# A change to a kernel

A Trainium2 kernel in raw Bass. Each change is traced through the code before it is run; then its result is given, and at the end why.

## The inputs

From the reference program:

~~~python
D_MODEL = 1024
BATCH = 1
SEQ = 512
DEPTH = 1
DEC_BATCH = 8
DEC_SEQ = 4
PAST_LEN = 1024
PAGE_SIZE = 128
NSA_HEADS = 8
NSA_KV = 2
HEAD_DIM = 64
NSA_GROUP = NSA_HEADS // NSA_KV
NSA_W = NSA_HEADS * HEAD_DIM
CMP_STRIDE = 16
CMP_LEN = 2 * CMP_STRIDE
CMP_HID = 128
SEL_BLK = 64
SEL_TOPK = 16
WINDOW = 512
Q_BLOCK = 64
ROPE_THETA = 500000.0
ROPE_DIM = HEAD_DIM // 4
HG_HEADS = 4
HG_DK = 128
HG_DV = 128
HG_W = HG_HEADS * HG_DV
HG_CHUNK = 32
MIX_W = NSA_W + HG_W
MEM_LEN = 256
CA_HEADS = 4
CA_HD = D_MODEL // CA_HEADS
FFN_HID = -(-8 * D_MODEL // (3 * 256)) * 256
IN_SIZES = [NSA_W, 3 * NSA_HEADS] + [NSA_KV * HEAD_DIM] * 6 + [HG_W] * 4
N_IN = sum(IN_SIZES)
EPS = 1e-6
FORCE_SCORE = 1e4
NEG = -1e30
kernel_name = "hymba_nsa_hgrn2_decoder_step"
~~~

The reference program's inputs, by name, type and shape:

~~~text
x_prompt: float32 [1, 512, 1024]
x_sample: float32 [8, 4, 1024]
cache_cmp_k: float32 [1, 80, 128, 2, 64]
cache_cmp_v: float32 [1, 80, 128, 2, 64]
cache_sel_k: float32 [1, 80, 128, 2, 64]
cache_sel_v: float32 [1, 80, 128, 2, 64]
cache_win_k: float32 [1, 8, 512, 2, 64]
cache_win_v: float32 [1, 8, 512, 2, 64]
state_hgrn: float32 [1, 8, 4, 128, 128]
cache_mem_k: float32 [1, 8, 256, 4, 256]
cache_mem_v: float32 [1, 8, 256, 4, 256]
page_table: int32 [8, 8]
mem_prompt: float32 [1, 256, 1024]
norm_mix: float32 [1, 1024]
w_in: float32 [1, 1024, 3352]
cmp_pe_k: float32 [1, 32, 64]
cmp_w1_k: float32 [1, 2048, 128]
cmp_w2_k: float32 [1, 128, 64]
cmp_pe_v: float32 [1, 32, 64]
cmp_w1_v: float32 [1, 2048, 128]
cmp_w2_v: float32 [1, 128, 64]
nsa_out_norm: float32 [1, 512]
hg_lb_logits: float32 [2, 512]
hg_out_norm: float32 [1, 512]
w_out: float32 [1, 1024, 1024]
norm_ca: float32 [1, 1024]
norm_mem: float32 [1, 1024]
ca_wq: float32 [1, 1024, 1024]
ca_wk: float32 [1, 1024, 1024]
ca_wv: float32 [1, 1024, 1024]
ca_wo: float32 [1, 1024, 1024]
norm_ffn: float32 [1, 1024]
ffn_w_gate: float32 [1, 1024, 2816]
ffn_w_up: float32 [1, 1024, 2816]
ffn_w_down: float32 [1, 2816, 1024]
final_norm: float32 [1024]
~~~

## The kernel

This version passes the check below. Parts that the changes do not touch are left out, as marked.

~~~python
from contextlib import ExitStack
import numpy as np
import concourse.bass as bass
from concourse import mybir
F32 = mybir.dt.float32
F32R = mybir.dt.float32r
I32 = mybir.dt.int32
ALU = mybir.AluOpType
ACT = mybir.ActivationFunctionType
AX = mybir.AxisListType.X
P = 128
DM = 1024
KT = DM // P
SEQ = 512
DB, DS = 8, 4
NSMP = DB * DS
TOK = SEQ + NSMP
HALF = TOK // 2
QT = SEQ // P
# ... lines 20 to 22 left out
NH, NG, HD = 8, 2, 64
NR = NH // NG
GW = NG * HD
# ... lines 26 to 28 left out
WIN = 512
CHID = 128
HH, HK = 4, 128
MEM = 256
# ... lines 33 to 37 left out
SCALE = HD ** -0.5
CSCALE = CD ** -0.5
CSEG = PAST // STR
NCB = CSEG - 1
PSEG = SEQ // STR
NPB = PSEG - 1
# ... lines 44 to 51 stand in the diff
    f = np.float32
    rows = np.arange(P)
    parts = {}
    parts["ident"] = np.eye(P)
    parts["causal"] = np.where(rows[None, :] <= rows[:, None], 0.0, NEG)
    t = np.arange(QT)[None, :, None] * P + rows[:, None, None]
# ... lines 58 to 84 left out
    parts["page_row"] = rows[:, None] % PROWS
    parts["bsel"] = (rows[:, None] // DS == np.arange(DB)[None, :])
    at, cols = {}, []
    n = 0
    for k, v in parts.items():
        at[k] = (n, v.shape[1])
# ... lines 91 to 96 stand in the diff
    def item(*n):
        ring.append(n)
    def chunk(*n):
        chunks.append(n)
    def used(*n):
        last[n] = len(ring) - 1
    def half(*n, key=None):
# ... lines 104 to 116 left out
    for c in ("cmp", "sel", "win", "gate", "q0", "q1"):
# ... lines 118 to 123 left out
        else:
            half(c, 0, key=(c, "p"))
        if c == "q0":
            item("gateT")
    for s in range(2):
        item("kT", s)
# ... lines 130 to 152 stand in the diff
            item("PTc", n // 8)
        item("PT", n)
        if n + 2 < len(heads):
            item("S", n + 2)
    for rd in range(2):
        item("sms", rd)
# ... lines 159 to 170 left out
        half(c, 1, key=(c, "s"))
# ... lines 172 to 217 left out
    for n in range(4):
        item("ffd", 2 * n)
        item("ffd", 2 * n + 1)
        for k in range(3):
            chunk("ffd", n, k)
            for m in range(2):
                half("ffd", n, k, m, key=("ffd", 2 * n + m) if k == 2 else None)
# ... lines 225 to 247 stand in the diff
        def sem(name):
            if name not in sems:
                sems[name] = ctx.enter_context(nc.semaphore(name))
            return sems[name]
        base = {}
        def sb(name, cols):
            base[name] = nc.sbuf_base
            return ctx.enter_context(nc.sbuf_tensor(name, [P, cols], F32))
        RS = [ctx.enter_context(nc.psum_tensor(f"ring{k}", [P, 1024], F32)) for k in range(3)]
        HOLD = ctx.enter_context(nc.psum_tensor("hold", [P, 1024], F32))
        psum_full = sem("psum_full")
        psum_free = [sem(f"psum_free{k}") for k in range(3)]
        hold_full, hold_free = sem("hold_full"), sem("hold_free")
        X = sb("x_res", KT * TOK)[:, :].rearrange("p (k t) -> p k t", k=KT)
        H = sb("h_norm", KT * TOK)[:, :].rearrange("p (k t) -> p k t", k=KT)
        MX = sb("mix", KT * TOK)[:, :].rearrange("p (k t) -> p k t", k=KT)
        W = sb("w_ring", WRING * WSLOT)[:, :].rearrange("p (s n) -> p s n", s=WRING)
        CST = sb("cst", sum(n for _, n in cat.values()))
        GV = sb("vectors", ROWV)
# ... lines 267 to 278 left out
        A = sb("arena", ARENA)
        top = {}
        def take(phase, n, first=None):
            at = top.get(phase, 0) if first is None else first
            top[phase] = at + n
            assert top[phase] <= ARENA, (phase, top[phase])
            return A[:, at:at + n]
# ... lines 286 to 290 left out
        qT = take("nsa", NR * TOK).rearrange("p (r t) -> p r t", r=NR)
        qrT = take("nsa", NR * TOK).rearrange("p (r t) -> p r t", r=NR)
        kT = take("nsa", 2 * TOK).rearrange("p (s t) -> p s t", s=2)
        vtok = take("nsa", 5 * 2 * GW).rearrange("p (t s d) -> p t s d", t=5, s=2)
        qbd = take("nsa", 512).rearrange("p (k n) -> p k n", k=2)
        gates = take("nsa", 5 * 24).rearrange("p (t n) -> p t n", t=5)
# ... lines 297 to 307 stand in the diff
        T0 = top["nsa"]
        qtok = take("nsa", 5 * NSAW, T0).rearrange("p (t n) -> p t n", t=5)
# ... lines 310 to 319 stand in the diff
        cS = take("nsa", 64)
        cPn = take("nsa", 64)
        sPT = take("nsa", 1024)
        mPT = take("nsa", 896)
        oacc = take("nsa", 384 + 128 + 64)
# ... lines 325 to 357 left out
        MNH, MNL = [rounded(n, base["arena"] + 4 * at, 2048).rearrange("p (k n) -> p k n", k=KT)
# ... lines 359 to 361 left out
        cb, smx, snm = small[:, 0:2], small[:, 2:6], small[:, 6:10]
# ... lines 363 to 373 left out
        def wsl(name):
            n = chunks[name]
            return W[:, n % WRING, :], wload[n % WRING], 16 * (n // WRING + 1)
        wload = [sem(f"weights_in{k}") for k in range(WRING)]
        rgather = [sem(f"raw_gathered{k}") for k in range(RAWS)]
# ... lines 379 to 384 stand in the diff
            n = raws[name]
            lst = list(raws)
            c = sum(gathered_tile(lst[m]) == gathered_tile(name) for m in range(n % RAWS, n + 1, RAWS))
            return (rgather if gathered_tile(name) else rload)[n % RAWS], 16 * c
        def raw_free(e, n):
            if n < RAWS:
# ... lines 391 to 426 left out
        class SplitsLo:
            def __init__(self, e, ops, first):
                self.e, self.ops, self.x = e, ops, first
            def upto(self, x):
                while self.x <= x:
                    w, kk, cols, _, _ = split_view(list(splits)[self.x])
# ... lines 433 to 438 left out
        def full(e, key):
            e.wait_ge(psum_full, ring[key] + 1)
        def evac(e, key):
            e.wait_ge(psum_free[ring[key] % 3], ring[key] // 3 + 1)
        def slot(key):
            return RS[ring[key] % 3]
        def freed(key):
            return psum_free[ring[key] % 3]
        block = ctx.enter_context(nc.Block())
        @block.tensor
        def _(pe):
            mm, tr = nc.tensor.matmul, nc.tensor.transpose
            def open_item(key):
                i = ring[key]
                if i >= 3:
                    pe.wait_ge(psum_free[i % 3], i // 3)
                return RS[i % 3]
            def open_hold(key):
                if hold[key]:
                    pe.wait_ge(hold_free, hold[key])
                return HOLD
# ... lines 460 to 564 left out
            def cmp_transpose(kv, n):
                s, c = raw_count(("c", kv, n))
                pe.wait_ge(s, c)
                raw = RAW[:, raws[("c", kv, n)] % RAWS, :]
                rows = P if n < 8 else SEQ // 8
                ps = open_item(("xk", kv, n))
                for j in range(8):
                    last = tr(ps[:, j * rows:(j + 1) * rows], raw[0:rows, j * GW:(j + 1) * GW],
                              ident[0:rows, 0:rows])
                    if j < 7:
# ... lines 575 to 601 stand in the diff
                        last = mm(o, w2[:, 0, :], h[:, :, g, :], start=True, stop=True)
                    else:
                        for b in range(cnt):
                            last = mm(ps[0:nb, b * GW + g * HD:b * GW + (g + 1) * HD], h[:, b, g, :], w2[:, 1, :],
                                      start=True, stop=True)
                last.then_inc(psum_full, 1)
            def compressed_scores():
                evac(pe, ("qT", 1, NR - 1))
                evac(pe, ("qT", 1, NR - 2))
                evac(pe, ("qT", 1, NR - 3))
                evac(pe, ("kvc", 0, 2))
                ps = open_item(("pcs",))
                for r in range(NR):
                    for i in range(QT):
                        for g in range(NG):
                            at = g * 512 + (r * QT + i) * NPB
                            last = mm(ps[:, at:at + NPB], qT[g * HD:(g + 1) * HD, r, i * P:(i + 1) * P],
# ... lines 619 to 646 stand in the diff
                    pe.wait_ge(sem("q0_copied"), 1)
                if r == 0 and i == 0:
                    pe.wait_ge(sem("q_padded"), g + 1)
                ps = open_item(("S", n))
                for s in range(2):
                    last = mm(ps[:, s * 512:s * 512 + (i + 1) * P], (qrT if g else qr0)[:, r, i * P:(i + 1) * P],
# ... lines 653 to 663 left out
            def weigh(n):
# ... lines 665 to 673 left out
                   start=True, stop=True)
                for s in range(2):
                    for k in range(i + 1):
                        at = (s * (i + 1) + k) * P
                        last = mm(o[:, 1 + s], PTb[:, n % 2, at:at + P], vtok[:, k, s, g * HD:(g + 1) * HD],
                                  start=(k == 0), stop=(k == i))
# ... lines 680 to 686 stand in the diff
                if n % 8 == 0:
                    ps = open_item(("PTc", i))
                    pe.wait_ge(sem("cmp_probs"), 1)
                    for hh in range(NH):
                        last = tr(ps[0:NPB, hh * P:(hh + 1) * P],
# ... lines 692 to 709 left out
            for rd in range(2):
# ... lines 711 to 720 left out
                mm(ps[:, 0:64], cst("gsum"), cPn, start=True, stop=True).then_inc(psum_full, 1)
                for kind, tiles, hk in (("sk", 8, "Ss"), ("wk", 4, "Sw")):
# ... lines 723 to 733 left out
                    last.then_inc(hold_full, 1)
# ... lines 735 to 750 left out
                for br, kind, tiles in ((1, "sv", 8), (2, "wv", 4)):
                    for b in range(4):
# ... lines 753 to 755 left out
                        rows = slice(32 * b, 32 * b + 32)
# ... lines 757 to 767 left out
                last.then_inc(hold_full, 1)
# ... lines 769 to 951 left out
            for b in range(DB):
# ... lines 953 to 961 left out
                last.then_inc(hold_full if b == DB - 1 else sem("cross_values_used"), 1)
            ps = open_item(("csO",))
            pe.wait_ge(hold_free, hold[("cO",)] + 1)
# ... lines 965 to 992 left out
        class Steps:
            def __init__(self, e, name):
                self.e, self.s, self.n = e, sem(name), 0
            def __call__(self, ins):
                ins.then_inc(self.s, 1)
# ... lines 998 to 1003 left out
        def p4(ps, cols=256):
            return ps[:, 0:4 * cols].rearrange("p (t n) -> p t n", t=4)
        @block.scalar
        def _(act):
            fn = nc.scalar.activation
            step = Steps(act, "act_step")
            COPY, EXP = ACT.Copy, ACT.Exp
            def copy_out(key, out_, in_):
                full(act, key)
                fn(out_, in_, COPY).then_inc(freed(key), 1)
            rms_count = [0]
            def rsqrt(y, m):
# ... lines 1016 to 1018 left out
                fn(y, y, EXP, scale=-0.5).then_inc(sem("rsqrt_guess"), 1)
            split_next = [0]
            def split_to(x):
                while split_next[0] <= x:
# ... lines 1023 to 1026 left out
                    fn(half_of(WH, y, kk, cols), w, COPY).then_inc(sem("weights_hi"), 1)
                    split_next[0] += 1
            def normalized_hi(n):
                for k in range(KT):
                    act.wait_ge(sem("normed_raw"), KT * n + k + 1)
                    fn(OPH[:, k, :], NTS[n][:, k % 2, :], COPY).then_inc(sem("normed_hi"), 1)
# ... lines 1033 to 1041 left out
            for name, dst in (("cmp", None), ("sel", 0), ("win", 1)):
# ... lines 1043 to 1046 left out
                if dst is None:
                    fn(ckcv[:, 0:QT, :], p4(slot(kp)), COPY).then_inc(freed(kp), 1)
                    split_to(x + 3)
                    copy_out(ks_, ckcv[0:NSMP, QT, :], slot(ks_)[0:NSMP, 0:256])
                else:
                    step(fn(ksw[:, 0:QT, dst, :], p4(slot(kp))[:, :, 0:GW], COPY))
                    fn(vtok[:, 0:QT, dst, :], p4(slot(kp))[:, :, GW:256], COPY).then_inc(freed(kp), 1)
# ... lines 1054 to 1056 left out
                    fn(vtok[0:NSMP, QT, dst, :], slot(ks_)[0:NSMP, GW:256], COPY).then_inc(freed(ks_), 1)
            copy_out(("gate", "p"), two(gateT[0:24, :]), halves(slot(("gate", "p")))[0:24])
            split_to(splits[("q0", 1)])
            for n in range(2):
# ... lines 1061 to 1068 left out
                if n == 0:
                    key = ("gateT",)
                    full(act, key)
                    step(fn(gates[:, 0:QT, :], p4(slot(key), 24), EXP, scale=-1.0))
                    fn(gates[0:NSMP, QT, :], slot(key)[0:NSMP, QT * 24:(QT + 1) * 24], EXP,
                       scale=-1.0).then_inc(freed(key), 1)
            for s in range(2):
                copy_out(("kT", s), kT[:, s, :], slot(("kT", s))[:, 0:TOK])
# ... lines 1077 to 1086 stand in the diff
                cnt, nb = (4, NCB) if g4 < 2 else (1, NPB)
                if kv == 0:
                    copy_out(key, kcT[:, 4 * g4:4 * g4 + cnt, 0:nb],
                             slot(key)[:, 0:cnt * nb].rearrange("p (b n) -> p b n", b=cnt))
# ... lines 1091 to 1127 stand in the diff
                act.wait_ge(sem("row_max"), n + 1)
                ps, L = slot(("S", n)), (i + 1) * P
                for s in range(2):
                    at = (g * NR + r) * 3 + 1 + s
                    ins = fn(Pb[:, n % 2, s * 512:s * 512 + L], ps[:, s * 512:s * 512 + L], EXP,
                             bias=snm[:, 2 * (n % 2) + s:2 * (n % 2) + s + 1], scale=SCALE,
                             accum_out=DEN[:, i, at:at + 1])
                    if s:
                        ins.then_inc(freed(("S", n)), 1)
# ... lines 1137 to 1148 left out
            for rd in range(2):
# ... lines 1150 to 1167 left out
                fn(mPT[:, 384:896], slot(key)[:, 384:896], COPY).then_inc(freed(key), 1)
# ... lines 1169 to 1188 left out
            fn(lb, lb, EXP).then_inc(sem("lb_exp"), 1)
# ... lines 1190 to 1192 left out
            for h in range(HH):
                key = ("hf", h)
                full(act, key)
                fn(two(hK[:, h, :]), halves(slot(key)), EXP, scale=-1.0).then_inc(freed(key), 1)
# ... lines 1197 to 1201 left out
            for h in range(HH):
                key = ("hg", h)
                full(act, key)
                fn(two(hG[:, h, :]), halves(slot(key)), EXP, scale=-1.0).then_inc(sem("out_gate_exp"), 1)
                split_to(splits[("hg", 0, 0)] + h + 2)
            def mixed_hi(k):
                fn(OPH[:, k, :], MX[:, k, :], COPY).then_inc(sem("mixed_hi"), 1)
# ... lines 1209 to 1211 left out
            def decays(h):
# ... lines 1213 to 1216 left out
                fn(E0, hB[:, h, :], EXP).then_inc(sem("decay_exp"), 1)
                act.wait_ge(sem("k_decay_in"), h + 1)
                fn(kdec, kdec, EXP).then_inc(sem("k_decay_exp"), 1)
            decays(0)
            for h in range(HH):
# ... lines 1222 to 1224 left out
                fn(kltok[0:NSMP, QT, :], slot(key)[0:NSMP, 512:640], COPY).then_inc(freed(key), 1)
                for L in range(1, len(LEVELS)):
# ... lines 1227 to 1231 left out
                    fn(LE[:, x % 2, 0:w], LD[:, x % 2, 0:w], EXP, scale=-1.0).then_inc(sem("level_exp"), 1)
# ... lines 1233 to 1253 left out
            for k in range(KT):
                act.wait_ge(sem("mem_raw"), k + 1)
                fn(MNH[:, k, :], mnT[:, k, :], COPY).then_inc(sem("mem_hi"), 1)
# ... lines 1257 to 1275 left out
            def cross_exps(i):
                key = ("cS", i)
                act.wait_ge(sem("cross_max"), i + 1)
                for h in range(CH):
                    x = 4 * (i % 2) + h
                    ins = fn(xP[:, i % 2, h * MEM:(h + 1) * MEM], slot(key)[:, h * MEM:(h + 1) * MEM], EXP,
# ... lines 1282 to 1302 left out
            for b2 in range(2):
                ins = fn(yPT[:, :, b2::2, 16 * b2:16 * b2 + 16],
# ... lines 1305 to 1314 left out
            for h in range(CH):
                ins = fn(MX[:, 2 * h:2 * h + 2, SEQ:TOK].rearrange("p k (b t) -> p k b t", b=DB),
# ... lines 1317 to 1320 left out
            ins.then_inc(freed(key), 1)
            evac(act, key)
            act.wait_ge(hold_free, len(hold))
            for i in range(QT):
                evac(act, ("cO", i))
            for k in range(KT):
                fn(OPH[:, k, :], MX[:, k, :], COPY).then_inc(sem("crossed_hi"), 1)
# ... lines 1328 to 1335 left out
            for n in range(FT // 2):
                for m in range(2):
# ... lines 1338 to 1342 left out
                    fn(two(ftmp[:, m, :]), halves(slot(key)), EXP, scale=-1.0).then_inc(sem("gate_exp"), 1)
                    split_to(F0 + 4 * n + m + 2)
                for m in range(2):
# ... lines 1346 to 1348 left out
                    fn(HIDH[:, j, :], htmp, COPY).then_inc(sem("hidden_hi"), 1)
# ... lines 1350 to 1357 left out
        def _(dve):
            v = nc.vector
            tt_, ts, stt, cp = v.tensor_tensor, v.tensor_scalar, v.scalar_tensor_tensor, v.tensor_copy
            step = Steps(dve, "dve_step")
# ... lines 1362 to 1373 left out
            def inverse_rms(key, n, width, scratch):
                full(dve, key)
                if n == TOK:
                    ts(two(MEAN[:, :]), halves(slot(key)), 1.0 / width, EPS, ALU.mult, ALU.add).then_inc(freed(key), 1)
                else:
                    ts(MEAN[:, 0:n], slot(key)[:, 0:n], 1.0 / width, EPS, ALU.mult, ALU.add).then_inc(freed(key), 1)
# ... lines 1380 to 1438 left out
            for rot in range(2):
                for r in range(NR):
                    evac(dve, ("qT", rot, r))
                src = qrT if rot else qT
                for g in range(NG):
                    for r in range(NR):
                        gs = slice(g * HD, (g + 1) * HD)
# ... lines 1446 to 1459 stand in the diff
                dve.wait_ge(sem("gelu_exp"), n + 1)
# ... lines 1461 to 1468 stand in the diff
            c4 = cP.rearrange("p (g r n) -> p g r n", g=NG, r=NR)
            ps4 = slot(key)[:, :].rearrange("p (g n) -> p g n", g=2)[:, :, 0:496].rearrange("p g (r n) -> p g r n", r=NR)
            for g in range(NG):
                ins = tt_(c4[:, g], ps4[:, g], bc(cst("cadd"), 1, NR), ALU.add)
                if g:
                    ins.then_inc(freed(key), 1)
# ... lines 1475 to 1479 left out
            tt_(c3, c3, bc(pmx, 2, NPB), ALU.subtract).then_inc(sem("pcs_in"), 1)
            dve.wait_ge(sem("pcs_exp"), 1)
# ... lines 1482 to 1485 left out
            ts(den, den, 1e-20, None, ALU.max).then_inc(sem("cmp_probs"), 1)
# ... lines 1487 to 1489 left out
            def row_max(n):
# ... lines 1491 to 1500 left out
                ts(snm[:, 2 * (n % 2):2 * (n % 2) + 2], mx, -SCALE, None, ALU.mult).then_inc(sem("row_max"), 1)
            def mix_branches(i, g):
                dve.wait_ge(hold_full, hold[("o", i, g)] + 1)
# ... lines 1504 to 1506 left out
                tt_(osum.rearrange("p (n d) -> p n d", n=12), HOLD[:, 0:768].rearrange("p (n d) -> p n d", n=12),
                    bc(rc12, 2, HD), ALU.mult).then_inc(hold_free, 1)
                dve.wait_ge(hold_free, hold[("o", i, g)] + 1)
# ... lines 1510 to 1519 left out
            for rd in range(2):
# ... lines 1521 to 1527 left out
                tt_(wS[:, 512:544], ps[:, 96:128], cst(f"snew{rd}"), ALU.add).then_inc(freed(key), 1)
                step(v.tensor_reduce(smx1[:, 0:1], cS[:, 0:NCB], AX, ALU.max))
                ts(snm1[:, 0:1], smx1[:, 0:1], -SCALE, None, ALU.mult).then_inc(sem("smp_cmp_in"), 1)
                dve.wait_ge(sem("smp_cmp_exp"), rd + 1)
                step(v.reciprocal(coef[:, 0:1], sden[:, 0:1]))
                ts(cPn, cPn, coef[:, 0:1], None, ALU.mult).then_inc(sem("smp_cmp"), 1)
                key = ("imp", rd)
                full(dve, key)
                v.tensor_reduce(imp, slot(key)[:, 0:64].rearrange("p (j c) -> p j c", c=4), AX,
                                ALU.add).then_inc(freed(key), 1)
# ... lines 1538 to 1542 left out
                dve.wait_ge(hold_full, hold[("Ss", rd)] + 1)
                for q in range(2):
                    ins = tt_(sS[:, q * 512:(q + 1) * 512].rearrange("p (j k e) -> p j k e", j=4, k=16),
                              HOLD[:, q * 512:(q + 1) * 512].rearrange("p (j k e) -> p j k e", j=4, k=16),
                              bc(drop, 2, 8).unsqueeze(1).broadcast_to([P, 4, 16, 8]), ALU.add)
                    if q:
                        ins.then_inc(hold_free, 1)
                        dve.wait_ge(hold_free, hold[("Ss", rd)] + 1)
# ... lines 1551 to 1553 left out
                ts(snm1[:, 1:2], smx1[:, 1:2], -SCALE, None, ALU.mult).then_inc(sem("smp_sel_in"), 1)
                dve.wait_ge(hold_full, hold[("Sw", rd)] + 1)
                cp(wS[:, 0:512], HOLD[:, 0:512]).then_inc(hold_free, 1)
                dve.wait_ge(hold_free, hold[("Sw", rd)] + 1)
# ... lines 1558 to 1560 left out
                ts(snm1[:, 2:3], smx1[:, 2:3], -SCALE, None, ALU.mult).then_inc(sem("smp_win_in"), 1)
# ... lines 1562 to 1567 left out
                dve.wait_ge(hold_full, hold[("PV", rd)] + 1)
                acc = oacc[:, 0:384].rearrange("p (b d) -> p b d", b=3)
                tt_(acc, HOLD[:, 0:384].rearrange("p (b d) -> p b d", b=3), bc(coef[:, 0:3], 2, P),
                    ALU.mult).then_inc(hold_free, 1)
                dve.wait_ge(hold_free, hold[("PV", rd)] + 1)
# ... lines 1573 to 1577 left out
                stt(o3, o2[:, HD:P], cst("isg")[:, 1:2], o2[:, 0:HD], ALU.mult, ALU.add).then_inc(sem("smp_o"), 1)
# ... lines 1579 to 1647 left out
            for h in range(HH):
# ... lines 1649 to 1659 left out
                for c in range(1, QT):
                    ins = stt(Sst[:, c, :], Sst[:, c - 1, :], E0[:, c * P + P - 1:c * P + P],
# ... lines 1662 to 1676 left out
                for L in range(len(LEVELS)):
# ... lines 1678 to 1706 left out
                    tt_(Atmp[:, 0:SEQ // 2].rearrange("p (c n) -> p c n", c=QT),
                        slot(key)[:, 0:SEQ // 2].rearrange("p (c n) -> p c n", c=QT), bc(m, 1, QT),
                        ALU.mult).then_inc(freed(key), 1)
# ... lines 1710 to 1720 left out
                stt(MX[:, 4 + h, :], slot(key)[:, 0:TOK], GV[:, V_HG + h:V_HG + h + 1], RSTD[:, :], ALU.mult,
                    ALU.mult).then_inc(freed(key), 1)
# ... lines 1723 to 1727 left out
            def residual(name, n_norm):
                norm_of[0] = n_norm
                for m in range(KT):
                    key = (name, m)
                    full(dve, key)
                    tt_(two(X[:, m, :]), two(X[:, m, :]), halves(slot(key)), ALU.add).then_inc(freed(key), 1)
# ... lines 1734 to 1747 left out
            for k in range(KT):
                dve.wait_ge(sem("mem_hi"), k + 1)
                ins = tt_(MNL[:, k, :], mnT[:, k, :], MNH[:, k, :].bitcast(F32), ALU.subtract)
            ins.then_inc(sem("mem_normed"), 1)
            normalize_split(1)
            for i in range(QT):
# ... lines 1754 to 1759 left out
                ts(xnm[:, x], xmx[:, x], -CSCALE, None, ALU.mult).then_inc(sem("cross_max"), 1)
# ... lines 1761 to 1773 left out
            dve.wait_ge(hold_full, hold[("cS",)] + 1)
            step(v.tensor_reduce(xmx[:, 0:1], HOLD[:, 0:MEM], AX, ALU.max))
            ts(msc[:, 0:1], xmx[:, 0:1], -CSCALE, None, ALU.mult).then_inc(sem("cross_smp_max"), 1)
            dve.wait_ge(hold_free, hold[("cS",)] + 1)
            step(v.reciprocal(msc[:, 1:2], msc[:, 1:2]))
            ts(yP, yP, msc[:, 1:2], None, ALU.mult).then_inc(sem("cross_smp"), 1)
# ... lines 1780 to 1788 left out
            for n in range(FT // 2):
                for m in range(2):
# ... lines 1791 to 1796 left out
                    tt_(two(t), two(t), halves(slot(key)), ALU.mult).then_inc(freed(key), 1)
                    evac(dve, key)
                for m in range(2):
# ... lines 1800 to 1806 left out
                    dve.sem_inc(freed(key), 1)
# ... lines 1808 to 1812 left out
        def _(pool):
# ... lines 1814 to 1817 left out
            def gather(count):
                for name in gather_list[gathered[0]:gathered[0] + count]:
                    n = raws[name]
                    raw_free(pool, n)
                    if name[0] == "c":
                        src, b = a["cache_cmp_" + "kv"[name[1]]], name[2]
                    else:
                        src, b = a["cache_sel_" + name[0][1]], 4 * name[1] + name[2]
                    g.indirect_dma_start(RAW[:, n % RAWS, :], None, src.rearrange(
                        "l n (r t) g d -> (l n r) (t g d)", r=PROWS), bass.IndirectOffsetOnAxis(
                            PGROW[:, b:b + 1], axis=0)).then_inc(rgather[n % RAWS], 16)
                gathered[0] += count
            pool.wait_ge(psum_full, ring[("xT", KT - 1)] + 1)
            g.memset(qbd.rearrange("p k n -> p (k n)"), 0.0).then_inc(sem("cleared"), 1)
            g.memset(qtok[:, QT, :], 0.0).then_inc(sem("cleared"), 1)
            g.memset(ksw[:, QT, :, :].rearrange("p s d -> p (s d)"), 0.0).then_inc(sem("cleared"), 1)
            pool.wait_ge(sem("pages_in"), 16 * NPAGE)
            pool.wait_ge(sem("cst_in"), 16)
# ... lines 1836 to 1842 stand in the diff
                g.dma_start(flat("p_" + kind).rearrange("(t p) c -> p t c", p=P), src[:, 0:QT]).then_inc(s, 16)
            counts = {"kv_out": 0}
            def kv_store(kind, src):
                store_rows(kind, src, sem("kv_out"))
                counts["kv_out"] += 16
                if kind[:3] != "win":
                    g.dma_start(flat("s_" + kind), src[0:NSMP, QT]).then_inc(sem("kv_out"), 16)
                    counts["kv_out"] += 16
                else:
                    for b in range(DB):
                        at = b * WIN + WIN - DS
                        g.dma_start(flat("s_" + kind)[at:at + DS, :],
                                    src[DS * b:DS * b + DS, QT]).then_inc(sem("kv_out"), 16)
# ... lines 1856 to 1869 left out
                kv_store(name + "_k", ksw[:, :, s, :])
            pool.wait_ge(sem("gates_done"), 1)
            g.dma_start(scr_g, gates[0:NSMP, QT, :]).then_inc(sem("gsmp_out"), 16)
            pool.wait_ge(sem("gsmp_out"), 16)
            for b in range(DB):
# ... lines 1875 to 1886 stand in the diff
            lo = SplitsLo(pool, g, DVE_SPLITS + 1)
            lo.upto(splits[("hi0", 1)])
            gather(12)
            def samples_out(rd):
                pool.wait_ge(sem("smp_o"), rd + 1)
# ... lines 1892 to 1903 left out
            for h in range(HH):
# ... lines 1905 to 1923 left out
                for n in range(2):
                    for b in (2 * h, 2 * h + 1):
                        rows = (WIN - DS) * GW
                        src = a["cache_win_" + "kv"[n]].rearrange("l b t g d -> (l b) (t g d)")[b, DS * GW:WIN * GW]
                        dst = out["s_win_" + "kv"[n]].rearrange("l b t g d -> (l b) (t g d)")[b, 0:rows]
                        g.dma_start(dst.rearrange("(a n) -> a n", a=16),
                                    src.rearrange("(a n) -> a n", a=16)).then_inc(sem("win_out"), 16)
# ... lines 1931 to 1936 left out
            for c, name, src in (("wk", "p_mem_k", mst), ("wv", "p_mem_v", mv)):
# ... lines 1938 to 1940 left out
                g.dma_start(out[name].rearrange("l b (m p) h d -> p (l b m) (h d)", p=P), src).then_inc(sem("mem_out"), 16)
# ... lines 1942 to 1947 left out
        def _(sp):
            def cols(name, at, n):
                return a[name][0, :, at:at + n].rearrange("(k p) n -> p k n", p=P)
            src = {("cmp",): cols("w_in", C_CK, 256), ("sel",): cols("w_in", C_SK, 256),
# ... lines 1952 to 1969 left out
            def weights(name):
                n = chunks[name]
                if n >= WRING:
                    before_ = order[n - WRING]
                    if before_ in chunk_last:
                        sp.wait_ge(psum_full, chunk_last[before_] + 1)
                    else:
                        sp.wait_ge(sem("weights_lo"), max(x for name_, x in splits.items() if name_[:-1] == before_) + 1)
                s = src[name]
                kk, w = s.shape[1], s.shape[2]
                dst, loaded, _ = wsl(name)
                sp.dma_start(dst[:, 0:kk * w].rearrange("p (k n) -> p k n", k=kk), s).then_inc(loaded, 16)
            def raw_tile(name):
                n = raws[name]
                slot_, s = RAW[:, n % RAWS, :], rload[n % RAWS]
                kind = name[0]
                if kind == "c" and name[2] == 8:
                    raw_free(sp, n)
                    sp.wait_ge(sem("cmp_rows_out"), 32)
                    sp.dma_start(slot_[0:SEQ // 8, :], out["p_cmp_" + "kv"[name[1]]].rearrange(
                        "l b (p t) g d -> (l b p) (t g d)", t=8)).then_inc(s, 16)
                elif kind in ("wk", "wv"):
                    raw_free(sp, n)
                    b = 4 * name[1] + name[2]
                    sp.dma_start(slot_[:, 0:512], a["cache_win_" + kind[1]][0, b].rearrange(
                        "(p t) g d -> p (t g d)", t=4)).then_inc(s, 16)
# ... lines 1996 to 1998 left out
            for name, at, rows in (("norm_mix", V_MIX, 8), ("norm_ca", V_CA, 8), ("norm_mem", V_MEM, 8),
                                   ("norm_ffn", V_FFN, 8), ("nsa_out_norm", V_NSA, 4), ("hg_out_norm", V_HG, 4)):
                sp.dma_start(VECS[at:at + rows, :], a[name][0].rearrange("(k p) -> k p", p=P)).then_inc(sem("vec_in"), 16)
# ... lines 2002 to 2009 left out
                weights(c)
            for n in range(NPAGE):
                sp.dma_start(PGID[n * PROWS:(n + 1) * PROWS, :],
                             bc(a["page_table"][:, n], 0, PROWS),
                             allow_slow_non_contiguous=True).then_inc(sem("pages_in"), 16)
# ... lines 2015 to 2022 stand in the diff
                if name[0] != "c":
                    raw_tile(name)
            def state(h):
                if h >= 2:
                    full(sp, ("o", h - 2))
# ... lines 2028 to 2030 left out
            sp.wait_ge(hold_full, hold[("PV", 1)] + 1)
# ... lines 2032 to 2059 left out
            for tt in range(QT + 1):
                evac(sp, ("y", tt))
                if tt < QT:
                    dst, n = out["y_prompt"][0, tt * P:(tt + 1) * P, :], P
                else:
                    dst, n = out["y_sample"].rearrange("b t n -> (b t) n"), NSMP
                sp.dma_start(dst, ymid[0:n, tt % 2, :]).then_inc(sem(f"y_out{tt % 2}"), 16)
# ... lines 2067 to 2089 left out
~~~

## The check

Each version is built for the chip and then run in the instruction-level simulator with its race detector on. The run must end, and the outputs must be finite and agree with the reference within bounds. A version can fail by a data race, a semaphore race, a deadlock, NaN or inf, wrong values, a read of memory that it has not written, or a refusal by the build. The simulator fills memory that was never written with NaN and refuses most reads of bytes that still belong to an earlier tile.

## Change 1, to the kernel above

~~~diff
--- before.py
+++ after.py
@@ -44,8 +44,8 @@
 C_Q, C_G, C_CK, C_SK, C_WK, C_HQ, C_HF, C_HI, C_HG = 0, 512, 536, 792, 1048, 1304, 1816, 2328, 2840
 LEVELS = [0, 1, 2, 4, 8, 16, 32, 64]
 WRING, WSLOT = 2, KT * 256
-ARENA = 27700
-RAWS, XKS = 4, 2
+ARENA = 28100
+RAWS, XKS = 4, 4
 ROWV = 88
 V_MIX, V_CA, V_MEM, V_FFN, V_FIN, V_NSA, V_HG, V_LB, V_PEK, V_PEV = 0, 8, 16, 24, 32, 40, 44, 48, 56, 72
 def constants():
@@ -91,6 +91,9 @@
         n += v.shape[1]
         cols.append(v.astype(f))
     return at, np.ascontiguousarray(np.concatenate(cols, 1), dtype=f)
+CGROUPS = [(0, 2), (0, 0), (0, 1), (1, 2), (1, 0), (1, 1)]
+def group_tiles(kv, g4):
+    return [8] if g4 == 2 else [4 * g4 + j for j in range(4)]
 def plan():
     ring, last, chunks = [], {}, []
     splits, free, signalled = [], [], [0]
@@ -130,23 +133,27 @@
     for rot in range(2):
         for r in range(NR):
             item("qT", rot, r)
-    seqs = [(g, j) for g in range(2) for j in range(4)] + [(2, 0)]
     for kv in range(2):
         chunk("w1", kv)
-        item("pe", kv)
-        for n in range(len(seqs)):
-            item("xk", kv, n)
-            if kv and n == 1:
-                item("kvc", 0, 2)
-            if kv and n == 3:
-                item("pcs")
-            if n == 7:
-                item("kvc", kv, 0)
-        item("kvc", kv, 1)
-        used("w1", kv)
+    def tiles(x):
+        for n in group_tiles(*CGROUPS[x]):
+            item("xk", CGROUPS[x][0], n)
+    for x in range(3):
+        tiles(x)
+    item("kvc", 0, 2)
+    tiles(3)
+    tiles(4)
+    item("kvc", 0, 0)
+    used("w1", 0)
+    item("pcs")
+    item("kvc", 0, 1)
+    tiles(5)
+    item("kvc", 1, 2)
+    item("kvc", 1, 0)
+    used("w1", 1)
     heads = [(i, g, r) for i in range(QT) for g in range(NG) for r in range(NR)]
     item("S", 0)
-    item("kvc", 1, 2)
+    item("kvc", 1, 1)
     item("S", 1)
     for n in range(len(heads)):
         if n % 8 == 0:
@@ -225,23 +232,23 @@
     item("sum", 3)
     for tt in range(QT + 1):
         item("y", tt)
-    hold = [("h", kv, g) for kv in range(2) for g in range(3)] + [("o", i, g) for i in range(QT) for g in range(NG)]
+    hold = [("h",) + x for x in CGROUPS] + [("o", i, g) for i in range(QT) for g in range(NG)]
     for rd in range(2):
         hold += [("Ss", rd), ("Sw", rd), ("PV", rd)]
     hold += [("cS",), ("cO",)]
-    raws = [("c", kv, n) for kv in range(2) for n in range(len(seqs))]
+    raws = [("c", kv, n) for kv, g4 in CGROUPS for n in group_tiles(kv, g4)]
     for rd in range(2):
         raws += [(k, rd, b) for k in ("sk", "wk", "sv", "wv") for b in range(4)]
     return ({n: i for i, n in enumerate(ring)}, {n: i for i, n in enumerate(hold)}, last,
             {n: i for i, n in enumerate(chunks)}, {n: i for i, n in enumerate(splits)}, free,
-            {n: i for i, n in enumerate(raws)}, seqs, heads)
+            {n: i for i, n in enumerate(raws)}, heads)
 def bc(ap, axis, n):
     ap = ap.unsqueeze(axis)
     shape = list(ap.shape)
     shape[axis] = n
     return ap.broadcast_to(shape)
 def build(nc, a, out, cat):
-    ring, hold, chunk_last, chunks, splits, split_free, raws, seqs, heads = plan()
+    ring, hold, chunk_last, chunks, splits, split_free, raws, heads = plan()
     ctx = ExitStack()
     with ctx:
         sems = {}
@@ -297,11 +304,12 @@
         gsmp = take("nsa", 6).rearrange("p (r n) -> p r n", r=2)
         DEN = take("nsa", 4 * 24).rearrange("p (i n) -> p i n", i=4)
         RAW = take("nsa", RAWS * 1024).rearrange("p (s n) -> p s n", s=RAWS)
-        XK = take("nsa", XKS * 1024).rearrange("p (s n) -> p s n", s=XKS)
+        XKA = take("nsa", XKS * 1024)
+        XK = XKA.rearrange("p (s n) -> p s n", s=XKS)
         HX = take("nsa", 2 * 504).rearrange("p (s n) -> p s n", s=2)
         HT = take("nsa", 504)
-        qr0 = XK.rearrange("p s n -> p (s n)").rearrange("p (r t) -> p r t", r=NR)
-        gateT = XK[:, 0, 0:TOK]
+        qr0 = XKA[:, 0:NR * SEQ].rearrange("p (r t) -> p r t", r=NR)
+        gateT = XKA[:, 0:TOK]
         kcT = take("nsa", 9 * NCB).rearrange("p (b n) -> p b n", b=9)
         vc = take("nsa", 9 * GW).rearrange("p (b n) -> p b n", b=9)
         w2 = take("nsa", 2 * HD).rearrange("p (k n) -> p k n", k=2)
@@ -310,10 +318,12 @@
         ckcv = take("nsa", 5 * 256).rearrange("p (t n) -> p t n", t=5)
         ksw = take("nsa", 5 * 256).rearrange("p (t s d) -> p t s d", t=5, s=2)
         rtmp = [take("nsa", 320) for _ in range(4)]
+        XKB = take("nsa", 4 * 1024, T0)
+        XKP = take("nsa", 4 * 3 * 64, T0 + 5120)
         Pb = take("nsa", 2 * 1024, T0).rearrange("p (s n) -> p s n", s=2)
         PTb = take("nsa", 2 * 1024).rearrange("p (s n) -> p s n", s=2)
         cP = take("nsa", 992)
-        PTc = take("nsa", 2 * 1024).rearrange("p (s n) -> p s n", s=2)
+        PTc = qT.rearrange("p r t -> p (r t)")[:, 0:2 * 1024].rearrange("p (s n) -> p s n", s=2)
         osum = take("nsa", 768)
         sS = take("nsa", 1056, T0)
         wS = take("nsa", 544)
@@ -379,6 +389,10 @@
         rload = [sem(f"raw_in{k}") for k in range(RAWS)]
         cload = [sem(f"cross_in{k}") for k in range(3)]
         sload = [sem(f"state_in{k}") for k in range(2)]
+        def block_rows(x):
+            return XKP if CGROUPS[x][1] == 2 else (XKA, XKB)[CGROUPS[x][1]]
+        def group_bank(x):
+            return HOLD[:, x % 2 * 512:x % 2 * 512 + 512]
         def gathered_tile(name):
             return (name[0] == "c" and name[2] < 8) or name[0] in ("sk", "sv")
         def raw_count(name):
@@ -575,27 +589,38 @@
                         yield
                 last.then_inc(psum_full, 1)
                 yield
-            def cmp_hidden(kv, n, between=()):
+            def cmp_hidden(x, between=(), each=0):
                 between = iter(between)
-                g4, j = seqs[n]
-                rows, nb = (P, NCB) if n < 8 else (SEQ // 8, NPB)
-                w = wsl(("w1", kv))[0].rearrange("p (k n) -> p k n", k=16)
-                evac(pe, ("xk", kv, n))
-                x = XK[:, n % XKS, 0:8 * rows].rearrange("p (m g s e) -> p m g e s", m=4, g=NG, e=2)
-                if j == 0:
-                    open_hold(("h", kv, g4))
-                o = HOLD[:, j * 2 * NCB:j * 2 * NCB + 2 * nb].rearrange("p (g s) -> p g s", g=NG)
+                kv, g4 = CGROUPS[x]
+                w, s, c = wsl(("w1", kv))
+                w = w.rearrange("p (k n) -> p k n", k=16)
+                if g4 == 2:
+                    pe.wait_ge(s, c)
+                    pe.wait_ge(sem("pe_column"), kv + 1)
+                for n in group_tiles(kv, g4):
+                    evac(pe, ("xk", kv, n))
+                if x >= 2:
+                    pe.wait_ge(hold_free, x - 1)
+                ng, nb = (3, NPB) if g4 == 2 else (8, NCB)
+                v = block_rows(x).rearrange("p (m a s e) -> p m a e s", m=4, a=ng, e=2)
+                o = group_bank(x)[:, 0:ng * nb].rearrange("p (a s) -> p a s", a=ng)
                 for k in range(16):
                     half, e, m = k // 8, k // 4 % 2, k % 4
-                    last = mm(o, w[:, k, :], x[:, m, :, e, half:half + nb], start=(k == 0), stop=(k == 15))
-                    if k == 15 and (j == 3 or n == 8):
+                    last = mm(o, w[:, k, :], v[:, m, :, e, half:half + nb], start=(k == 0), stop=(k == 15))
+                    if k == 15:
                         last.then_inc(hold_full, 1)
-                    next(between, None)
+                    for _ in range(each):
+                        next(between, None)
+            def cmp_tiles(*groups):
+                for x in groups:
+                    for n in group_tiles(*CGROUPS[x]):
+                        yield from cmp_transpose(CGROUPS[x][0], n)
             def cmp_out(kv, g4):
                 ps = open_item(("kvc", kv, g4))
-                pe.wait_ge(sem("cmp_hid"), kv * 3 + g4 + 1)
+                x = CGROUPS.index((kv, g4))
+                pe.wait_ge(sem("cmp_hid"), x + 1)
                 cnt, nb = (4, NCB) if g4 < 2 else (1, NPB)
-                h = HX[:, g4 % 2, 0:cnt * 2 * nb].rearrange("p (b g n) -> p b g n", b=cnt, g=NG)
+                h = HX[:, x % 2, 0:cnt * 2 * nb].rearrange("p (b g n) -> p b g n", b=cnt, g=NG)
                 for g in range(NG):
                     if kv == 0:
                         o = ps[g * HD:(g + 1) * HD, 0:cnt * nb].rearrange("p (b n) -> p b n", b=cnt)
@@ -619,28 +644,20 @@
                                       kcT[g * HD:(g + 1) * HD, 8, 0:NPB], start=True, stop=True)
                 last.then_inc(psum_full, 1)
             pe.wait_ge(sem("w2_in"), 32)
-            for kv in range(2):
-                w, s, c = wsl(("w1", kv))
-                w = w.rearrange("p (k n) -> p k n", k=16)
-                pe.wait_ge(s, c)
-                ps = open_item(("pe", kv))
-                evac(pe, ("vec",))
-                for k in range(16):
-                    last = mm(ps[:, 0:1], w[:, k, :], GV[:, V_PEK + 16 * kv + k:V_PEK + 16 * kv + k + 1],
-                              start=(k == 0), stop=(k == 15))
-                last.then_inc(psum_full, 1)
-                for _ in cmp_transpose(kv, 0):
-                    pass
-                for n in range(1, len(seqs)):
-                    cmp_hidden(kv, n - 1, cmp_transpose(kv, n))
-                    if kv and n == 1:
-                        cmp_out(0, 2)
-                    if kv and n == 3:
-                        compressed_scores()
-                    if n == 7:
-                        cmp_out(kv, 0)
-                cmp_hidden(kv, 8)
-                cmp_out(kv, 1)
+            for _ in cmp_tiles(0):
+                pass
+            cmp_hidden(0, cmp_tiles(1), 2)
+            cmp_hidden(1, cmp_tiles(2), 2)
+            cmp_out(0, 2)
+            cmp_hidden(2, cmp_tiles(3, 4), 3)
+            cmp_out(0, 0)
+            cmp_hidden(3)
+            compressed_scores()
+            cmp_out(0, 1)
+            cmp_hidden(4, cmp_tiles(5), 2)
+            cmp_out(1, 2)
+            cmp_hidden(5)
+            cmp_out(1, 0)
             def score(n):
                 i, g, r = heads[n]
                 if n == 0:
@@ -680,7 +697,7 @@
                 if r == NR - 1:
                     last.then_inc(hold_full, 1)
             score(0)
-            cmp_out(1, 2)
+            cmp_out(1, 1)
             score(1)
             for n in range(len(heads)):
                 i = heads[n][0]
@@ -1077,10 +1094,9 @@
             for rot in range(2):
                 for r in range(NR):
                     copy_out(("qT", rot, r), (qrT if rot else qT)[:, r, :], slot(("qT", rot, r))[:, 0:TOK])
-            def gelu_exp(n):
-                act.wait_ge(sem("gelu_in"), n + 1)
-                g4 = n % 3
-                w = 504 if g4 < 2 else 2 * NPB
+            def gelu_exp(x):
+                act.wait_ge(sem("gelu_in"), x + 1)
+                w = 504 if CGROUPS[x][1] < 2 else 2 * NPB
                 fn(HT[:, 0:w], HT[:, 0:w], EXP, scale=-2 * 0.7978845608028654).then_inc(sem("gelu_exp"), 1)
             def cmp_result(kv, g4):
                 key = ("kvc", kv, g4)
@@ -1091,37 +1107,53 @@
                 else:
                     copy_out(key, vc[0:nb, 4 * g4:4 * g4 + cnt, :],
                              slot(key)[0:nb, 0:cnt * GW].rearrange("p (b n) -> p b n", b=cnt))
-            for kv in range(2):
-                copy_out(("pe", kv), cb[:, kv:kv + 1], slot(("pe", kv))[:, 0:1])
-                for n in range(9):
-                    rows = P if n < 8 else SEQ // 8
-                    key = ("xk", kv, n)
-                    full(act, key)
-                    dst = XK[:, n % XKS, 0:8 * rows].rearrange("p (m g s) -> p m g s", m=4, g=NG)
-                    from_ = slot(key)[:, 0:8 * rows].rearrange("p (m a s) -> p m a s", m=4, a=2)
-                    for g in range(NG):
-                        for e in range(2):
-                            ins = fn(dst[e * HD:(e + 1) * HD, :, g, :], from_[g * HD:(g + 1) * HD, :, e, :], COPY)
-                            if g and e:
-                                ins.then_inc(freed(key), 1)
-                            else:
-                                step(ins)
-                    if kv and n == 1:
-                        cmp_result(0, 2)
-                    if kv and n == 4:
-                        act.wait_ge(sem("pcs_in"), 1)
-                        fn(cP, cP, EXP, scale=SCALE).then_inc(sem("pcs_exp"), 1)
-                    if n == 6:
-                        gelu_exp(3 * kv)
-                    if n == 7:
-                        cmp_result(kv, 0)
-                gelu_exp(3 * kv + 1)
-                cmp_result(kv, 1)
-                if kv:
-                    act.wait_ge(hold_full, hold[("h", 1, 2)] + 1)
-                    fn(qr0[0:HD], qrT[0:HD, :, 0:SEQ], COPY).then_inc(sem("q0_copied"), 1)
-                gelu_exp(3 * kv + 2)
+            def cmp_rows(x, j):
+                kv, g4 = CGROUPS[x]
+                rows = P if g4 < 2 else SEQ // 8
+                key = ("xk", kv, group_tiles(kv, g4)[j])
+                full(act, key)
+                if g4 < 2:
+                    dst = block_rows(x).rearrange("p (m b g s) -> p m b g s", m=4, b=4, g=NG)[:, :, j]
+                else:
+                    dst = block_rows(x).rearrange("p (m g s) -> p m g s", m=4, g=3)
+                from_ = slot(key)[:, 0:8 * rows].rearrange("p (m a s) -> p m a s", m=4, a=2)
+                for g in range(NG):
+                    for e in range(2):
+                        ins = fn(dst[e * HD:(e + 1) * HD, :, g, :], from_[g * HD:(g + 1) * HD, :, e, :], COPY)
+                        if g and e:
+                            ins.then_inc(freed(key), 1)
+                        else:
+                            step(ins)
+            cmp_rows(0, 0)
+            for j in range(4):
+                cmp_rows(1, j)
+            act.wait_ge(sem("t_stored"), 1)
+            for j in range(4):
+                cmp_rows(2, j)
+                if j == 0:
+                    gelu_exp(0)
+            cmp_result(0, 2)
+            cmp_rows(3, 0)
+            for j in range(4):
+                if j == 1:
+                    gelu_exp(1)
+                cmp_rows(4, j)
+            cmp_result(0, 0)
+            gelu_exp(2)
+            act.wait_ge(sem("pcs_in"), 1)
+            fn(cP, cP, EXP, scale=SCALE).then_inc(sem("pcs_exp"), 1)
+            cmp_result(0, 1)
+            for j in range(4):
+                cmp_rows(5, j)
+                if j == 0:
+                    gelu_exp(3)
             cmp_result(1, 2)
+            gelu_exp(4)
+            cmp_result(1, 0)
+            act.wait_ge(hold_full, hold[("h", 1, 0)] + 1)
+            fn(qr0[0:HD], qrT[0:HD, :, 0:SEQ], COPY).then_inc(sem("q0_copied"), 1)
+            gelu_exp(5)
+            cmp_result(1, 1)
             split_to(splits[("hi0", 1)])
             def exps(n):
                 i, g, r = heads[n]
@@ -1446,14 +1478,30 @@
                         o = qbd[gs, rot, :].rearrange("p (b g r t) -> p b g r t", b=DB, g=NG, r=NR)[:, :, g, r, :]
                         step(cp(o, src[gs, r, SEQ:TOK].rearrange("p (b t) -> p b t", b=DB)))
                 dve.sem_inc(sem("q_diag"), 1)
+            def pe_column(kv):
+                evac(dve, ("vec",))
+                if kv == 0:
+                    step(v.memset(XKP, 0.0))
+                else:
+                    dve.wait_ge(hold_full, hold[("h", 0, 2)] + 1)
+                src = GV[:, V_PEK + 16 * kv:V_PEK + 16 * kv + 16].rearrange("p (h e m) -> p h e m", h=2, e=2)
+                dst = XKP.rearrange("p (m a s e) -> p a s e m", m=4, a=3, e=2)[:, 2, 0:2]
+                for half in range(2):
+                    ins = cp(dst[:, half], src[:, half])
+                    if half:
+                        ins.then_inc(sem("pe_column"), 1)
+                    else:
+                        step(ins)
+            pe_column(0)
             def gelu(n):
-                g4 = n % 3
+                kv, g4 = CGROUPS[n]
                 w = 504 if g4 < 2 else 2 * NPB
-                x, t = HX[:, g4 % 2, 0:w], HT[:, 0:w]
-                dve.wait_ge(hold_full, hold[("h", n // 3, g4)] + 1)
-                evac(dve, ("pe", n // 3))
-                ts(x, HOLD[:, 0:w], cb[:, n // 3:n // 3 + 1], None, ALU.add).then_inc(hold_free, 1)
-                dve.wait_ge(hold_free, hold[("h", n // 3, g4)] + 1)
+                x, t, ps = HX[:, n % 2, 0:w], HT[:, 0:w], group_bank(n)
+                dve.wait_ge(hold_full, hold[("h", kv, g4)] + 1)
+                if g4 == 2:
+                    step(cp(cb[:, kv:kv + 1], ps[:, w:w + 1]))
+                ts(x, ps[:, 0:w], cb[:, kv:kv + 1], None, ALU.add).then_inc(hold_free, 1)
+                dve.wait_ge(hold_free, hold[("h", kv, g4)] + 1)
                 step(tt_(t, x, x, ALU.mult))
                 step(ts(t, t, 0.044715, 1.0, ALU.mult, ALU.add))
                 tt_(t, t, x, ALU.mult).then_inc(sem("gelu_in"), 1)
@@ -1461,8 +1509,10 @@
                 step(ts(t, t, 1.0, None, ALU.add))
                 step(v.reciprocal(t, t))
                 tt_(x, x, t, ALU.mult).then_inc(sem("cmp_hid"), 1)
-            for n in range(3):
-                gelu(n)
+            gelu(0)
+            pe_column(1)
+            gelu(1)
+            gelu(2)
             key = ("pcs",)
             dve.wait_ge(sem("t_stored"), 1)
             full(dve, key)
@@ -1836,7 +1886,7 @@
             g.tensor_scalar(PGROW[:, :], PGID[:, :], float(PROWS), cst("page_row"), ALU.mult,
                             ALU.add).then_inc(sem("page_rows"), 1)
             pool.wait_ge(sem("page_rows"), 1)
-            gather(RAWS)
+            gather(RAWS - 1)
             def flat(name):
                 return out[name].rearrange("l b t g d -> (l b t) (g d)")
             def store_rows(kind, src, s):
@@ -1875,12 +1925,11 @@
                 rd, q = b // 4, 32 * (b % 4)
                 g.dma_start(gsmp[q:q + 32, rd, :],
                             scr_g[DS * b:DS * b + DS, :].rearrange("t (h n) -> h t n", h=NH)).then_inc(sem("gsmp_in"), 16)
-            gather(8 - RAWS)
             pool.wait_ge(sem("kv_out"), counts["kv_out"])
             pool.wait_ge(sem("cmp_rows_out"), 32)
             pool.sem_inc(sem("t_stored"), 1)
-            gather(8)
-            pool.wait_ge(hold_full, hold[("h", 1, 2)] + 1)
+            gather(16 - (RAWS - 1))
+            pool.wait_ge(hold_full, hold[("h", 1, 0)] + 1)
             g.memset(qr0[HD:P], 0.0).then_inc(sem("q_padded"), 1)
             pool.wait_ge(sem("q0_copied"), 1)
             g.memset(qrT[0:HD, :, 0:SEQ], 0.0).then_inc(sem("q_padded"), 1)
@@ -2015,8 +2064,8 @@
             for c in order[2:8]:
                 weights(c)
             raw_tile(("c", 0, 8))
+            raw_tile(("c", 1, 8))
             weights(("hi0",))
-            raw_tile(("c", 1, 8))
             weights(("hi1",))
             weights(("hf", 0))
             for name in raws:
~~~

### Trace

1. The diff, hunk by hunk.
- Constants: `ARENA` goes from 27700 to 28100 and `XKS` from 2 to 4.
- `CGROUPS` and `group_tiles`: six groups, x=0..5, being (0,2),(0,0),(0,1),(1,2),(1,0),(1,1).
- `plan`: ring order, `hold` order and `raws` order now follow the groups; the `pe` items are gone.
- Arena: `XKA` (4096 columns), `XKB` at T0 (4096), `XKP` at T0+5120 (768); `PTc` moves onto `qT`.
- `block_rows` and `group_bank`: HOLD is split by x%2.
- PE: `cmp_hidden(x)` is batched by group, with new waits on `pe_column` and `hold_free`.
- ACT: `cmp_rows`, with a `t_stored` wait before x=2.
- DVE: `pe_column`, and `gelu` indexed by x.
- Pool and SP: gather counts 3 and 13; the second `raw_tile` moves before `weights(("hi0",))`.

2. Space. T0 rises by 2048 because of XK. Below T0 the printed `take` calls sum to 7352 (qT through gates) + 6 + 96 + 4096 + 4096 + 1008 + 504 + 567 + 1152 + 128 = 19005. The qtok, ckcv, ksw and rtmp run ends at T0+2560+1280+1280+1280 = T0+6400. That gives about 25405 plus a few left-out lines, against 28100. XKP ends at T0+5888, inside rtmp. The total SBUF sum cannot be formed; growth is 1600 bytes per partition.

3. PSUM. HOLD has 1024 fp32 columns, two banks. `group_bank(x)` uses 0..511 or 512..1023. A normal group is 8·63 = 504 columns and a small one 3·31 = 93, so each output stays in one bank, as the Trainium skill's PSUM page requires. Is the bank free? x=2 waits `hold_free` ≥ 1, from gelu(0); x=5 waits ≥ 4, from gelu(3). The bank of x-2 is released each time, and the other bank may be read meanwhile without collision.

4. Interleave. `cmp_hidden(0, cmp_tiles(1), 2)` pulls 32 times; four tiles of 8 yields are 32, and the last yield follows `last.then_inc(psum_full, 1)`. For x=2, 48 pulls cover 5 tiles, 40 yields. For x=4, 32 cover 4. No transpose is dropped, and PE order matches the ring: tiles 0,1,2, kvc(0,2), tiles 3,4, kvc(0,0), pcs, kvc(0,1), tiles 5, kvc(1,2), kvc(1,0), then S0 and kvc(1,1).

5. Does the ACT wait on `t_stored` hang? Pool reaches its increment after `gather(3)`, which fills raws n=1,2,3; n=0 is SP's tile (0,8). The increment waits for `kv_out` and `cmp_rows_out`, neither of which needs cmp rows. Tile n=4 is gathered after it, and ACT waits for that tile in `cmp_rows(1, 3)`, before its own `t_stored` wait. No cycle appears. SP's tile (1,8) is n=9 and needs the slot of n=5, transposed during x=1, while `weights(("hi0",))` comes later and is not needed by then.

6. HX reuse. gelu(2) writes HX[0] after `hold_full` for x=2. PE issued `cmp_out(0, 2)`, the reader of HX[0], before that, and matmuls complete in program order by the TensorE page. gelu(3) follows `cmp_out(0, 0)` in the same way, and gelu(4) follows `cmp_out(0, 1)`. This closes.

7. XKA and XKB reuse. `cmp_rows(4, j)` writes XKA after `full` on a transpose issued inside `cmp_hidden(2)`, behind the matmuls of x=1 that read XKA. `cmp_rows(5, j)` writes XKB behind x=2 likewise. XKB overlies qtok, ckcv and part of ksw, whose stores are closed by `act.wait_ge(sem("t_stored"), 1)` before x=2.

8. The bias column. `dst = XKP...[:, 2, 0:2]` holds the 16 position values in a=2, s=0 and 1, indexed (half, e, m), as the matmul's k = half·8 + e·4 + m requires. Output column 2·31 = 62 is then the bias, and `w = 2 * NPB` = 62 reads it. The value is right if the bytes of XKP are right.

9. Who orders the writers of XKP? First trip, x=0. DVE runs:
`step(v.memset(XKP, 0.0))`
which covers all 768 columns on all 128 partitions. ACT runs `cmp_rows(0, 0)`, whose `dst` is `block_rows(0)` = XKP with a=0 and 1. The two overlap on 512 columns.

Question: does ACT wait for the memset? The printed waits in `cmp_rows` are `full(act, key)`, which is `psum_full` for ("xk", 0, 8), and its own steps. That count comes from PE's transposes in `cmp_tiles(0)`. PE waits there for the raw tile and for a ring slot last used by a qT item, which ACT frees in `copy_out`. The raw tile waits for `cmp_rows_out`.

10. Could the signal come through `pe_column`? Its increment is after the memset, but its only printed wait is `pe.wait_ge(sem("pe_column"), kv + 1)` in `cmp_hidden(0)`. That stands after the loop `for _ in cmp_tiles(0)`, so the transposes that release ACT are already issued. The semaphore orders the memset before the matmuls, not before the ACT copies.

Could it come through `q_diag`? `dve.sem_inc(sem("q_diag"), 1)` stands before `pe_column(0)`, so no wait on it covers the memset. `step` on DVE increments `dve_step`, DVE's own chain. Whatever DVE did in the left-out lines before this also precedes the memset.

11. The other direction: does DVE wait for ACT's copies before the memset? `pe_column(0)` waits only `evac(dve, ("vec",))`, and before it DVE waited for the qT evacuations. Neither includes ("xk", 0, 8). So both orders are open. After the last qT copy DVE still makes 16 `qbd` copies, each through `step`, while PE needs only eight transposes before ACT writes. The memset can well land on top of the copied rows. This is an unordered write against write on SBUF bytes, on every schedule.

12. Remaining XKP accesses. `pe_column(1)` waits `hold_full` for ("h", 0, 2), so it follows x=0's matmuls, and it writes a=2 only. `cmp_rows(3, 0)` writes a=0 and 1, so those two are disjoint. `osum` at T0+5088..5856 overlaps XKP but is used after the groups. The rtmp bytes under XKP belong to the rotations, which the qT transposes already depended on.

13. PTc on qT. `compressed_scores` and the qbd copies read qT before `cmp_probs`, which the PTc transposes need, so the ACT or DVE copy into PTc comes later. The left-out lines hold the copy itself.

14. Weighing. The rest traces clean as far as printed. The XKP memset on DVE against the ACT copies of tile (0,8) has no semaphore in either direction, and it is met at the first group. If the detector did not report it, erased rows would give wrong values for the prompt's compressed keys. The forecast is that the run is stopped by a data race on XKP.

Verdict before the run: it fails with a data race (chance of passing: 6 in 100).

### Result

The version failed with a data race.

~~~text
RaceCondition: Single-core race (core 0)
WRITE(arena) without proper synchronization with prior op WRITE(arena) which is Activation instruction #58, but this WRITE is only synchronized with Activation instructions through #57.
Prior Instruction I-9175 : ACT Activation wait:S[psum_full]>=33 out=[dt.float32@arena_set+26685:[[28100, 64], [192, 4], [1, 64]]] in=[dt.float32@ring2_set:[[1024, 64], [128, 4], [1, 64]], 0, 1, 0] func=ActivationFunctionType.Copy  update:S[act_step]++1
Current Instruction I-10715 : DVE Memset wait:S[psum_free0]>=1 out=[dt.float32@arena_set+26685:[[28100, 128], [1, 768]]] mode=Const constant=0  update:S[dve_step]++1
~~~

## Trying a fix

Step 9 found this: I-10715 is `step(v.memset(XKP, 0.0))`, 768 columns from arena column 26685, and I-9175 is the first copy of `cmp_rows(0, 0)`, Activation instruction #58. The repair must make ACT wait for the memset; `pe_column` already signals it.

~~~diff
--- before.py
+++ after.py
@@ -1125,4 +1125,5 @@
                         else:
                             step(ins)
+            act.wait_ge(sem("pe_column"), 1)
             cmp_rows(0, 0)
             for j in range(4):
~~~

ACT's first rows now follow the memset and the first bias column. No cycle: `pe_column(0)` needs ACT's qT copies, which precede the wait. The second increment comes after `hold_full` of group 0, which needs these rows, so the count is safe. No space changes. The other XKP writes are on disjoint columns or behind matmuls. What remains is a fault that the race hid, such as one in left-out lines about `PTc`; a pass is likely. Chance of passing: 77 in 100.

The patched version passed the check.

The run confirms that one wait removes the reported race and that no second fault shows in the simulator; the patched version was not run on a chip. The patch cures the fault by ordering memset before copies. It keeps the whole change and gives up any overlap of the Scalar engine's first tile copy with the memset. The wait also covers the two position copies, whose columns are disjoint, slightly more order than needed. The try's "must" is too strong: the copies fill a=0 and 1 whole, so a clear of a=2 alone would also leave the memset and the copies no column in common. The forecast's `PTc` fault, a guess at left-out lines, did not appear.

## Why change 1 failed

The deciding rule is in the Trainium skill's architecture page: engines run in parallel and synchronise only through semaphores. Before the change, in the printed lines only the Scalar engine copied the rows into XK, and the bias column came from its own `item("pe", kv)`, so no clear had to come before those copies. Pool's later clear of `qr0`, which lies on XK, waits for `hold_full`.

A chip would be exposed too: a late memset would zero copied rows before the group's matmuls. Which write lands last on a chip is not run.

The trace in hindsight. The forecast was right, and steps 9 to 11 reached the real cause.

Step 11 is false in "After the last qT copy DVE still makes 16 `qbd` copies". The loop evacuates rot 0, makes its 8 copies, and only then waits for rot 1, so only the 8 copies of rot 1 must follow the last qT copy. The finding does not need that number.

Steps 12 and 13 lean on left-out lines: the rotations that use rtmp under XKP, and the copy into PTc. The patched version keeps both layouts and passed, which settles those doubts for the simulator. It does the same for the HOLD banks in step 3 and the `t_stored` wait in step 5.

To carry over. When a change adds a clear of a buffer that another engine fills, check whether the clear's extent covers the filled bytes, and, where it does, whether a chain of waits puts the clear before the filler's first write to those bytes rather than only before the reader.
